# A change to a kernel

A Trainium2 kernel in raw Bass. Each change is traced through the code before it is run; then its result is given, and at the end why.

## The inputs

From the reference program:

~~~python
D_MODEL = 1024
BATCH = 1
SEQ = 1024
DEPTH = 1
BRANCH_WIDTH = D_MODEL // 2
N_BRANCHES = 3
GM_CHUNK = 128
GM_GROUPS = 8
GM_GROUP_DIM = BRANCH_WIDTH // GM_GROUPS
DN_HEADS = 4
DN_HEAD_DIM = BRANCH_WIDTH // DN_HEADS
DN_CHUNK = 64
CONV_WIDTH = 4
SB_HEADS = 8
SB_HEAD_DIM = BRANCH_WIDTH // SB_HEADS
SB_BLOCK = 128
D_FF = 4 * D_MODEL
NORM_EPS = 1e-6
PROJ_SIZES = (BRANCH_WIDTH, BRANCH_WIDTH, BRANCH_WIDTH, BRANCH_WIDTH, BRANCH_WIDTH, BRANCH_WIDTH, DN_HEADS, DN_HEADS, BRANCH_WIDTH, BRANCH_WIDTH, BRANCH_WIDTH, N_BRANCHES * D_MODEL)
P_IN = 9 * BRANCH_WIDTH + 2 * DN_HEADS + N_BRANCHES * D_MODEL
kernel_name = "hybrid_gated_gmlp_deltanet_stickbreaking"
_drawn_inputs = setup_inputs
def setup_inputs(seed: int = 0) -> dict:
    key = jax.random.key(seed)
    ks = jax.random.split(key, 16)
    f32 = jnp.float32
    nrm = lambda k, shp: jax.random.normal(k, shp, f32)
    x = nrm(ks[0], (BATCH, SEQ, D_MODEL))
    norm_g = 1.0 + 0.05 * nrm(ks[1], (DEPTH, 4, D_MODEL))
    w_in = nrm(ks[2], (DEPTH, D_MODEL, P_IN)) * D_MODEL ** -0.5
    b_in = 0.01 * nrm(ks[3], (DEPTH, P_IN))
    sgu_ln_g = 1.0 + 0.05 * nrm(ks[4], (DEPTH, BRANCH_WIDTH))
    sgu_ln_b = 0.01 * nrm(ks[5], (DEPTH, BRANCH_WIDTH))
    w_spatial = nrm(ks[6], (DEPTH, GM_GROUPS, GM_CHUNK, GM_CHUNK)) * GM_CHUNK ** -0.5
    b_spatial = 1.0 + 0.05 * nrm(ks[7], (DEPTH, GM_GROUPS, GM_CHUNK))
    conv_w = nrm(ks[8], (DEPTH, CONV_WIDTH, 3 * BRANCH_WIDTH)) * CONV_WIDTH ** -0.5
    a_log = jnp.log(jax.random.uniform(ks[9], (DEPTH, DN_HEADS), f32, 1.0, 16.0))
    dt = jnp.exp(jax.random.uniform(ks[10], (DEPTH, DN_HEADS), f32, float(np.log(1e-3)), float(np.log(1e-1))))
    dt_bias = dt + jnp.log(-jnp.expm1(-dt))
    dn_norm_g = 1.0 + 0.05 * nrm(ks[11], (DEPTH, DN_HEAD_DIM))
    w_branch = nrm(ks[12], (DEPTH, N_BRANCHES, BRANCH_WIDTH, D_MODEL)) * BRANCH_WIDTH ** -0.5
    w_out = nrm(ks[13], (DEPTH, D_MODEL, D_MODEL)) * D_MODEL ** -0.5
    w_ff1 = nrm(ks[14], (DEPTH, D_MODEL, D_FF)) * D_MODEL ** -0.5
    w_ff2 = nrm(ks[15], (DEPTH, D_FF, D_MODEL)) * D_FF ** -0.5
    return {"x": x, "norm_g": norm_g, "w_in": w_in, "b_in": b_in,
            "sgu_ln_g": sgu_ln_g, "sgu_ln_b": sgu_ln_b, "w_spatial": w_spatial, "b_spatial": b_spatial,
            "conv_w": conv_w, "a_log": a_log, "dt_bias": dt_bias, "dn_norm_g": dn_norm_g,
            "w_branch": w_branch, "w_out": w_out, "w_ff1": w_ff1, "w_ff2": w_ff2}
def setup_inputs(seed=0):
    import zlib
    import numpy as np
    out = dict(_drawn_inputs(seed))
    spreads = {}
    factors = {'b_in': 4.605, 'sgu_ln_g': 4.056, 'sgu_ln_b': 8.0, 'b_spatial': 2.834, 'dn_norm_g': 2.815}
    for name, (base, spread) in spreads.items():
        noise = np.random.default_rng([zlib.crc32(name.encode()), seed]).standard_normal(out[name].shape)
        drawn = base * np.exp(spread * noise) if base else spread * noise
        out[name] = jnp.asarray(drawn.astype(out[name].dtype))
    for name, factor in factors.items():
        out[name] = (out[name] * factor).astype(out[name].dtype)
    return out
~~~

## The kernel

This version passes the check below. Parts that the changes do not touch are left out, as marked.

~~~python
import concourse.bass as bass
from concourse import mybir
from contextlib import ExitStack
import numpy as np
P = 128
D = 1024
S = 1024
KT = D // P
HALF = 512
BW = 512
EPS = 1e-6
NCH = S // P
# ... lines 13 to 21 left out
N_ST = 12
# ... lines 23 to 45 left out
def hybrid_decoder_layer(nc, xT, w_stream, w_bd, w_spT, cols_in, consts_in, outT):
# ... lines 47 to 54 left out
    qT = nc.dram_tensor("hidden_quarters", (7, 16, P, HALF), f32, kind="Internal").ap()
# ... lines 56 to 62 left out
    with top:
# ... lines 64 to 173 left out
        with outer:
# ... lines 175 to 177 left out
            sum_x1 = sb("sum_x1", [P, S])
            c_sq = [sb("c_sq", [P, HALF]), consts[:, C_LEV:C_LEV + 4, :].rearrange("p n c -> p (n c)")]
            f_t = [sb(f"f_t{s}", [P, HALF]) for s in range(2)]
# ... lines 181 to 198 left out
        root_out, root_x1, n_sq = sum_sq, sum_x1, f_t
# ... lines 200 to 227 left out
        gw_load, gu_load = sem("gw_load"), sem("gu_load")
# ... lines 229 to 236 left out
        dn_tt, dn_b = ([sem(f"{n}{g}") for g in range(2)] for n in ("dn_tt", "dn_b"))
# ... lines 238 to 242 left out
        z_ready, b_ready, keep_ready, p_ready, a_raw, a_ready = (
            sem(n) for n in ("z_ready", "b_ready", "keep_ready", "p_ready", "a_raw", "a_ready"))
        turned, at_read, av_done, av_read, masks_set = (
            sem(n) for n in ("turned", "at_read", "av_done", "av_read", "masks_set"))
        y_stored = [sem(f"y_stored{T}") for T in range(2)]
        g_load = [sem(f"g_load{r}") for r in range(2)]
# ... lines 249 to 252 left out
        g_masked = sem("g_masked")
        y1_ld, yc_ld = [sem(f"y1_ld{r}") for r in range(2)], [sem(f"yc_ld{k}") for k in range(4)]
        y1_hr, ya_hr, yc_hr = sem("y1_hr"), sem("ya_hr"), sem("yc_hr")
        y_lr = [sem(n) for n in ("y1_lr", "ya_lr", "yc_lr")]
        gate_ld = [sem(f"gate_ld{s}") for s in range(2)]
        gate_sig = [sem(f"gate_sig{s}") for s in range(2)]
        first_raw, x_first, first_up, first_low = g_load, gw_load, g_masked, g_root
        m_added, mh_ready, ml_ready = sem("m_added"), sem("mh_ready"), sem("ml_ready")
        x_ld = x1_back = x_in
        x1_st = [sem(f"x1_st{h}") for h in range(2)]
        o_sq, o_added, o_total, o_ln, o_root = (sem(n) for n in ("o_sq", "o_added", "o_total", "o_ln", "o_root"))
        c_scaled, x1_ready, c_squared, c_added, c_hi, c_lo = (
            sem(n) for n in ("c_scaled", "x1_ready", "c_squared", "c_added", "c_hi", "c_lo"))
        c_total, c_ln, c_root = sem("c_total"), sem("c_ln"), sem("c_root")
        f_sqr, f_hr, f_lr = sem("f_sqr"), sem("f_hr"), sem("f_lr")
        e_sq, e_added, e_total, e_ln, e_root = (sem(n) for n in ("e_sq", "e_added", "e_total", "e_ln", "e_root"))
        st_mm, st_hi, st_lo, st_sum, st_copy, st_add, st_f = z_ready, b_ready, keep_ready, p_ready, turned, av_done, a_ready
        MM0, HI0, LO0, SUM0, COPY0, ADD0, F0 = 96, 96, 96, 96, 96, 1 + 48, 96
# ... lines 271 to 277 stand in the diff
        old_ld, old_st, OLD0, old_sum, OLDSUM0 = yc_ld[2], yc_ld[3], 16, masks_set, 7
        c_up, c_low, CUP0 = hi_ready[0], lo_ready[0], 64
        ev_a, ev_d = bank_read
        e_scaled, out_ready, out_st = sem("e_scaled"), sem("out_ready"), sem("out_st")
        def tile_of(t, k):
            return t[:, ds(k, 1), :].rearrange("p k s -> p (k s)")
        def settle(eng):
            eng.sem_inc(apart, 1)
        def end_phase(eng, k):
            eng.drain().then_inc(phase, 1)
            eng.wait_ge(phase, 5 * k)
        def leave_phase(pe):
            pe.drain().then_inc(phase, 1)
        def load_weights(sp, n, s, back=0):
            sp.wait_ge(lo_ready[s], n)
            sp.dma_start(w_raw[s][:], w_stream[n - back, s]).then_inc(raw_loaded[s], 16)
        def split_hi(act, n, s, free=False):
            act.wait_ge(raw_loaded[s], 16 * n + 16)
# ... lines 296 to 322 left out
        def product_half(pe, n, s, hf, a_hi, a_lo, fills, ready=None):
# ... lines 324 to 347 left out
        def take_projection(act, n, s, hf, func, shift=0):
# ... lines 349 to 354 left out
        def store_projection(sp, n, s, early=False, shift=0):
# ... lines 356 to 363 left out
        def sp_block(sp, n, s, early=False):
# ... lines 365 to 404 left out
        class Beside:
            def __init__(self, n0, weights, funcs):
                self.n0, self.funcs, self.slot, self.at, self.sum = n0, funcs, 0, 0, 0.0
                self.weights, self.total, self.split = weights, 32 * len(funcs), 0
            def steps(self):
# ... lines 410 to 412 left out
                out = range(self.at, end)
                self.at = end
# ... lines 415 to 432 left out
        def dve_beside(dve, b, lag=0):
            b.steps()
            end = b.at if b.at == b.total else b.at - lag
# ... lines 436 to 488 left out
        for m in range(N_ST):
            SEQ += ([(m + 1, 1)] if m + 1 < N_ST else []) + [(m, 4), (m, 3)]
            SEQ += [(m + 1, p) for p in (2, 6, 5, 7)] if m + 1 < N_ST else []
        MM = {mp: MM0 + i + 1 for i, mp in enumerate(SEQ)}
# ... lines 493 to 495 left out
        EVENTS = {"11": 1, "22": 2, "21": 3, "12": 4}
# ... lines 497 to 499 left out
        def quarter(p, lower):
            a = act_lo if lower else act_hi
            if p in (5, 7, 4):
                return (q_lo if lower else q_hi)[(5, 7, 4).index(p)][:]
# ... lines 504 to 506 left out
        QP = {1: 0, 2: 1, 3: 2, 4: 3, 5: 4, 6: 5, 7: 6}
        PLACES = [[(0, 0), (2, 0), (4, 0), (6, 0), (0, 1), (2, 1), (4, 1)], [(1, 0), (3, 0), (5, 0), (1, 1), (3, 1), (5, 1), (6, 1)]]
        ROLES = {"11": 0, "22": 1, "21": 2, "12": 3, "t1": 4, "t2": 5, "t4": 6, "t3": 3}
        QUARTERS = {"11": 1, "21": 2, "22": 3, "t1": 5, "t3": 7, "t2": 6, "t4": 4}
        SUMS = {"t1": 1, "t3": 2, "t2": 3, "t4": 4}
        def mixed_half(b, hf):
            return mixed[:, b, HALF * hf:HALF * hf + HALF]
        def place(m, role):
            return mixed_half(*PLACES[m % 2][ROLES[role]])
# ... lines 516 to 520 left out
        SUM_OF = {c: SUM0 + 4 * N_ST + 1 + sum(x[0] in (5, 6, 7, 3) for x in CH[:c]) for c in range(N_CH) if CH[c][0] in (5, 6, 7, 3)}
# ... lines 522 to 525 left out
        at, users, counts = 0, [None] * 4, list(WLD0)
        for c, (p, np_, kq) in enumerate(CH):
            wide = 2 if p in (5, 7, 3) else 1
            at += at % 2 if wide == 2 else 0
            HALVES[c] = [(at + j) % 4 for j in range(wide)]
# ... lines 531 to 537 left out
            at += wide
# ... lines 539 to 542 left out
        def weight_slot(c, lower):
            j = c % 4
            return (w_lo if lower else w_hi)[j // 2][:, 4 * (j % 2):4 * (j % 2) + 4, :]
        def temp(c):
            p, np_, kq = CH[c]
            return mixed_half(2 * kq + 1, 0) if p == 5 else c_sq[kq % 2][:, 0:HALF]
        def temp_before(c):
            p, np_, kq = CH[c]
            same = [x for x in range(c) if CH[x][0] in (6, 7, 3) and CH[x][2] % 2 == kq % 2]
            return same[-1] if same else None
        def weight_source(c):
            return temp(c) if c in SUM_OF else raw_half(HALVES[c][0])
        def cell(p, kq, lower):
            if p in (2, 6, 4):
                return ((q_lo if lower else q_hi)[kq] if kq < 3 else (y_lo if lower else y_hi))[:]
            a = act_lo if lower else act_hi
            return a[:, 4 * (kq % 2):4 * (kq % 2) + 4, half_of(kq // 2)]
        def chain_bank(np_):
# ... lines 561 to 568 stand in the diff
        PREP.update({20 + j: [40 + j] for j in range(8)})
        for c in range(29, 37):
            PREP.setdefault(c, []).extend([48 + 2 * (c - 29), 49 + 2 * (c - 29)])
        PREP.update({c: [64 + 2 * (c - 57), 65 + 2 * (c - 57)] for c in range(57, 65)})
        PREP.update({65 + j: [80 + j] for j in range(16)})
# ... lines 574 to 585 stand in the diff
        SQUARES += [(7, 0, 97)] + [(2 * np_, 1, 101 + 4 * np_) for np_ in range(4)]
        FINISH = {100: 0, 101: 1, 103: 2, 104: 3, 106: 4, 107: 5, 109: 6, 110: 7}
        def st_source(m, s):
            g, t = 1 + m // 4, m % 4
            return w_stream[40 + 8 * g + 2 * s + t // 2, t % 2]
        def half_of(hf):
            return slice(HALF * hf, HALF * hf + HALF)
        def half_pass(n0):
            return [(b, n0 + b // 2, b % 2) for b in range(8)]
        def half_product(pe, n, s, hf, a_hi, a_lo, fills, ready=None):
            pe.wait_ge(lo_ready[s], n + 1)
            pe.wait_ge(bank_read[s], 1 + fills)
            t = half_of(hf)
            for k in range(KT):
                if ready is not None:
                    pe.wait_ge(*ready(k))
                nc.tensor.matmul(g_bank[s][:], w_hi[s][:, k, :], a_hi[:, k, t], start=(k == 0), stop=False)
                nc.tensor.matmul(g_bank[s][:], w_hi[s][:, k, :], a_lo[:, k, t], start=False, stop=False)
# ... lines 604 to 615 left out
        def _(sp):
# ... lines 617 to 632 left out
            for one in (*stored, dn_yst, *dn_taken, *y_stored, at_read, av_done, ml_ready, f_lr):
# ... lines 634 to 693 left out
            def load_v(r):
                sp.dma_start(g_v[:, 2 * r:2 * r + 2, :], pT[ROW_V[r]:ROW_V[r] + 2].rearrange("k p s -> p k s")).then_inc(g_load[r], 16)
# ... lines 696 to 703 left out
            for i in range(4):
                for b in range(6):
                    n, s = PAIR_DN + 3 * i + b // 2, b % 2
                    load_weights(sp, n + 1, s, back=-dn_shift(n + 1))
                    if b == 4 and i < 3:
                        for g in range(2):
                            sp.wait_ge(dn_taken[g], 1 + dn_use(i, DN_STAGES.index(f"y{N_LEV - 1}")))
# ... lines 711 to 770 left out
            def load_x1(r):
                hf, q = divmod(r, 4)
                t = half_of(hf)
                sp.dma_start(x_end[:, 2 * q:2 * q + 2, t], x1T[2 * q:2 * q + 2, :, t].rearrange("k p s -> p k s")).then_inc(x1_back[r], 16)
# ... lines 775 to 779 left out
                n = PAIR_OUT + 2 + r
                load_x(r)
                stream(n, n + 1, 0 if n < PAIR_OUT + 4 else 4)
            def store_hidden(e, row, hf):
                sp.wait_ge(f_sqr, e + 1)
                sp.dma_start(fT[row, :, half_of(hf)], f_t[e % 2][:]).then_inc(f_st[e % 2], 16)
            def load_st(m, s):
                sp.wait_ge(lo_ready[s], PAIR_ST + m)
                if m:
                    sp.wait_ge(st_sum, SUM0 + 4 * m)
                sp.dma_start(w_raw[s][:], st_source(m, s)).then_inc(raw_loaded[s], 16)
            for hf in range(2):
                for b, n, s in half_pass(PAIR_FF + 4 * hf):
                    store_hidden(8 * hf + b, b, hf)
                    if n + 2 < PAIR_ST:
                        load_weights(sp, n + 2, s, back=4 if n + 2 < PAIR_FF + 4 else 8)
                    elif n + 2 == PAIR_ST:
# ... lines 797 to 806 stand in the diff
                else:
                    for v in range(2):
                        sp.wait_ge(f_st[v], FST0[v] + 16 * 8)
                    sp.wait_ge(t_lo, TLO0 + 16)
                for h, (row, hf) in enumerate(((t, 0), (t, 1), (4 + t, 0), (4 + t, 1))):
                    sp.dma_start(ring(h)[0], fT[row, :, half_of(hf)]).then_inc(old_ld, 16)
            def store_old(t):
                sp.wait_ge(old_sum, OLDSUM0 + 4 * t + 4)
                for h, p in enumerate((5, 7, 4, 6)):
                    sp.dma_start(qT[QP[p], t], ring(h)[0]).then_inc(old_st, 16)
            def load_quarter(u):
                p, j = PHASES[u // 16], u % 16
                at, h, n = ring(u)
# ... lines 820 to 832 stand in the diff
                p, np_, kq = CH[c]
                if c < 4:
                    sp.wait_ge(lo_ready[1], PAIR_ST + N_ST)
                    sp.wait_ge(st_sum, SUM0 + 4 * N_ST)
                    sp.wait_ge(lo_ready[0], PAIR_ST + N_ST)
                for x in NEEDS[c]:
                    sp.wait_ge(*((st_sum, SUM_OF[x]) if x in SUM_OF else (c_low, CUP0 + x + 1)))
                w = [w_stream[44 + 8 * kq + np_, s] for s in range(2)]
                k1, k2 = slice(0, HALF), slice(HALF, 2 * HALF)
                if p == 5:
                    sp.dma_start(w_raw[HALVES[c][0] // 2][:], w[1]).then_inc(w_ld[HALVES[c][0]], 16)
                    return
                one = w[0][:, k1] if p in (1, 6, 7) else w[0][:, k2] if p in (2, 3) else w[1][:, k2]
                sp.dma_start(raw_half(HALVES[c][0]), one).then_inc(w_ld[HALVES[c][0]], 16)
                if p == 7:
                    sp.dma_start(raw_half(HALVES[c][1]), w[1][:, k1]).then_inc(w_ld[HALVES[c][1]], 16)
                if p == 3:
# ... lines 850 to 854 left out
            for i in range(len(SEQ) + 2):
                now, late = late, []
                m, p = SEQ[i - 1] if 0 < i <= len(SEQ) else (0, 0)
                if p in EVENT_AT and p != 3:
                    late.append((m, EVENT_AT[p]))
                for one in now:
                    store_event(*one)
                if i == 2:
                    for s in range(2):
                        load_st(1, s)
                if p in (4, 3) and m + 2 < N_ST:
                    load_st(m + 2, 0 if p == 4 else 1)
                if p == 4 and 1 <= m < N_ST - 1:
                    for c in ("t1", "t3", "t2"):
                        store_sum(m - 1, c)
                if p == 3 and 1 <= m < N_ST - 1:
                    store_sum(m - 1, "t4")
                if p == 7 and m % 2 == 1 and m <= 7:
# ... lines 873 to 896 stand in the diff
                sp.dma_start(x_end[:, 2 * q:2 * q + 2, t], x1T[2 * q:2 * q + 2, :, t].rearrange("k p s -> p k s")).then_inc(x1_back[r], 16)
            for c in range(-1, N_CH):
                while last_raw + 1 < N_CH and last_raw + 1 <= c + 5 and all(used_at(x) <= c for x in NEEDS[last_raw + 1]):
                    last_raw += 1
                    load_raw(last_raw)
                while last_quarter + 1 < 112 and LO_SLOT.get(ring_before(last_quarter + 1), -1) <= c:
                    last_quarter += 1
                    load_quarter(last_quarter)
                if 9 <= c < 17 and c % 2 == 0:
                    store_sum(N_ST - 1, ("t1", "t3", "t2", "t4")[(c - 10) // 2])
                x = c + 3
# ... lines 908 to 919 stand in the diff
                    sp.dma_start(outT[k, :, half_of(hf)], mixed[:, k, half_of(hf)]).then_inc(out_st, 16)
            sp.wait_ge(out_st, 16 * 2 * KT)
        @block.scalar
        def _(act):
            exp_ln_tables()
            act.wait_ge(g_loaded, 16)
            def root0(hf):
                t = slice(HALF * hf, HALF * hf + HALF)
                act.wait_ge(x_ss, hf + 1)
                nc.scalar.activation(rstd0[:, t], d_bank[hf][:], ACT.Ln, scale=1.0 / D, bias=eps).then_inc(x_ln, 1)
                act.wait_ge(x_ln, hf + 1)
                nc.scalar.activation(rstd0[:, t], rstd0[:, t], ACT.Exp, scale=-0.5).then_inc(x_root, 1)
            for hf in range(2):
                t = slice(HALF * hf, HALF * hf + HALF)
                for k in range(KT):
                    if hf == 0 and k in (0, 2, 3):
                        first_hi(act, max(0, k - 2), 1 if k else 0)
# ... lines 937 to 1155 left out
            def take_x1(hf, k):
# ... lines 1157 to 1163 left out
                act.dma_start(x1T[k, :, t], mixed[:, k, t]).then_inc(x1_st[hf], 16)
# ... lines 1165 to 1180 left out
            def square_hidden(e):
                act.wait_ge(bank_read[e % 2], 1 + FILLS_OUT + PAIR_FF - PAIR_OUT + e // 2 + 1)
                nc.scalar.activation(f_t[e % 2][:], f_t[e % 2][:], ACT.Square).then_inc(f_sqr, 1)
            def square_event(m, c):
                act.wait_ge(st_f, F0 + 4 * m + EVENTS[c])
                nc.scalar.activation(place(m, c), place(m, c), ACT.Square).then_inc(f_sqr, 1)
# ... lines 1187 to 1192 left out
            def later_upper(m, p):
                act.wait_ge(st_sum, SUM0 + 4 * m + {5: 1, 7: 2, 6: 3, 3: 4}[p])
                if m:
                    act.wait_ge(st_mm, MM[m - 1, p])
                elif p == 5:
                    act.wait_ge(blk_done[1], PAIR_ST)
                hi, lo, k = W_OF[p]
                nc.scalar.activation(hi[:, k:k + 4, :], s_t[{5: 0, 7: 1, 6: 2, 3: 0}[p]][:, 0:HALF].rearrange("p (k c) -> p k c", c=P), ACT.Copy).then_inc(st_hi, 1)
            def fourth_upper(m):
                act.wait_ge(raw_loaded[1], 16 * (PAIR_ST + m) + 16)
                act.wait_ge(*((st_mm, MM[m - 1, 4]) if m else (blk_done[1], PAIR_ST)))
                nc.scalar.activation(w_hi[1][:, 4:8, :], w_raw[1][:, HALF:2 * HALF].rearrange("p (k c) -> p k c", c=P), ACT.Copy).then_inc(hi_ready[1], 1)
            def first_upper(m):
                act.wait_ge(raw_loaded[0], 16 * (PAIR_ST + m) + 16)
                act.wait_ge(*((st_mm, MM[m - 1, 2]) if m else (blk_done[0], PAIR_ST)))
                nc.scalar.activation(w_hi[0][:], w_raw[0][:].rearrange("p (k c) -> p k c", k=KT), ACT.Copy).then_inc(hi_ready[0], 1)
            def copy_product(m, p):
                act.wait_ge(st_mm, MM[m, p])
                if m:
                    act.wait_ge(st_add, ADD0 + 3 * (m - 1) + ADDS[{1: "11", 6: "12", 7: "22"}[p]])
                nc.scalar.activation({1: p_first, 6: p_second, 7: p_third}[p], z_bank[m % 2][:], ACT.Copy).then_inc(st_copy, 1)
# ... lines 1214 to 1220 stand in the diff
                    act.wait_ge(st_mm, MM[N_ST - 1, 3])
                else:
                    act.wait_ge(st_mm, MM0 + 84 + LAST_USE[p] + j // 4 + 1)
                nc.scalar.activation(cell(p, j // 4, 0)[:, j % 4, :], at, ACT.Copy).then_inc(f_hr, 1)
            def chunk_upper(c):
                act.wait_ge(st_mm, MM0 + 84 + c - 3 if c >= 4 else MM[N_ST - 1, (1, 2, 5, 4)[c]])
                if c in SUM_OF:
                    act.wait_ge(st_sum, SUM_OF[c])
                else:
                    for h, n in LOADED[c]:
                        act.wait_ge(w_ld[h], n)
                nc.scalar.activation(weight_slot(c, 0), weight_source(c).rearrange("p (k c) -> p k c", c=P), ACT.Copy).then_inc(c_up, 1)
            def square_out(i):
                b, hf, slot = SQUARES[i]
                if i == 0:
                    act.wait_ge(f_lr, 1 + 96)
                if i >= 2:
                    act.wait_ge(e_added, 1 + i - 1)
                if hf and b % 2 == 0:
                    act.wait_ge(ev_d, EV0 + 12 + b // 2 + 1)
                elif hf:
                    act.wait_ge(ev_d, EV0 + 12)
                elif b % 2:
# ... lines 1244 to 1246 left out
                nc.scalar.activation(n_sq[i % 2][:], mixed_half(b, hf), ACT.Square).then_inc(e_sq, 1)
            for hf in range(2):
                for b, n, s in half_pass(PAIR_FF + 4 * hf):
# ... lines 1250 to 1258 left out
                    elif b == 6:
                        first_upper(0)
                    square_hidden(8 * hf + b)
                    if hf:
                        if b == 0:
                            act.wait_ge(c_lo, 2 * KT)
                            for v in range(2):
                                act.wait_ge(x1_st[v], 16 * KT)
# ... lines 1267 to 1274 left out
            for i in range(len(SEQ) + 1):
                now, late = late, []
                m, p = SEQ[i - 1] if i else (0, 0)
                more = m + 1 < N_ST
# ... lines 1279 to 1294 left out
                    first_upper(m + 1)
                if p == 5 and more:
                    later_upper(m + 1, 6)
                    later_upper(m + 1, 5)
                if p == 7 and more:
                    later_upper(m + 1, 7)
                if p == 4 and more:
                    fourth_upper(m + 1)
                if p == 3 and more:
                    later_upper(m + 1, 3)
                if (m, p) == (N_ST - 1, 4):
                    chunk_upper(0)
                    chunk_upper(1)
                for u in FRONT.get((m, p), []):
                    quarter_upper(u)
            for c in range(N_CH):
                if c and CH[c - 1][2] == 3 and CH[c - 1][0] in (1, 5, 4):
# ... lines 1312 to 1322 stand in the diff
                    chunk_upper(c + 2)
                for u in PREP.get(c, []):
                    quarter_upper(u)
                if c == 1:
                    square_event(N_ST - 1, "12")
                for i, (b, hf, slot) in enumerate(SQUARES):
                    if slot == c:
                        square_out(i)
                if c == 99:
                    inverse_norm(act, 0, root_out, e_total, e_ln, e_root)
            square_out(15)
            inverse_norm(act, 1, root_out, e_total, e_ln, e_root)
        @block.tensor
        def _(pe):
            pe.wait_ge(ones_set, 1)
            for n in range(WARM):
                nc.tensor.matmul(c_bank[:, 0:P], ones[:], ones[:], start=True, stop=True)
# ... lines 1340 to 1474 left out
            for i in range(4):
                for x, name in enumerate(DN_STAGES):
                    for g in range(2):
# ... lines 1478 to 1486 left out
                        if name[0] == "x":
                            pe.wait_ge(dn_b[g], (N_LEV - 1) * i + int(name[1:]))
                        for m in range(4):
# ... lines 1490 to 1493 left out
                            elif name == "qk":
                                last = nc.tensor.matmul(o, chunk(d_x[1], n), chunk(d_q, n), start=True, stop=True)
                            elif name == "kT":
                                last = nc.tensor.transpose(o, chunk(d_x[1], n), ident)
                            elif name == "vT":
                                last = nc.tensor.transpose(o, chunk(d_x[2], n), ident)
                            elif name[0] == "t":
                                last = nc.tensor.transpose(o, d_TT[:, n, :], ident)
                            elif name[0] == "x":
                                last = nc.tensor.matmul(o, d_B[:, n, :], d_T[:, n, :], start=True, stop=True)
                            elif name[0] == "y":
# ... lines 1505 to 1597 left out
            for hf in range(2):
                for b, n, s in half_pass(PAIR_FF + 4 * hf):
                    half_product(pe, n, s, hf, act_hi, act_lo, FILLS_OUT + n - PAIR_OUT,
                                 ready=(lambda k: (c_lo, KT * hf + k + 1)) if b == 0 else None)
                    if b == 0:
                        total_of(pe, hf, sum_x1, (c_added, 1 + 8 * hf + 8), c_total)
                        if hf == 0:
                            total_of(pe, 1, sum_sq, (o_added, 1 + 16), o_total)
            def seventh(m, p):
# ... lines 1607 to 1613 left out
                if p == 1 and m >= 2:
                    pe.wait_ge(st_f, F0 + 4 * (m - 2) + EVENTS["21"])
# ... lines 1616 to 1631 left out
                last.then_inc(st_mm, 1)
            for m, p in SEQ:
                seventh(m, p)
            for c, (p, np_, kq) in enumerate(CH):
                pe.wait_ge(c_low, CUP0 + c + 1)
                if np_ == 0:
                    pe.wait_ge(f_lr, 1 + U0[p] + 4 * kq + 4)
                if kq == 0:
                    if p == 1:
                        pe.wait_ge(*((st_f, F0 + 4 * (8 + np_) + EVENTS["21"]) if np_ >= 2 else (bank_read[np_], 1 + FILLS_F2)))
                    elif p == 2:
                        pe.wait_ge(*((ev_d, EV0 + np_ - 1) if np_ >= 2 else (st_add, ADD0 + 3 * N_ST)))
                    elif p == 5:
                        pe.wait_ge(*((ev_a, EV0 + 4 + np_ - 1) if np_ >= 2 else (ev_d, EV0 + 3 + np_)))
                    elif p == 6:
                        pe.wait_ge(ev_a, EV0 + np_ + 1)
                    elif p == 7:
                        pe.wait_ge(ev_d, EV0 + 4 + np_ + 1)
                    elif p == 4:
# ... lines 1651 to 1660 left out
                last.then_inc(st_mm, 1)
# ... lines 1662 to 1668 left out
        def _(dve):
# ... lines 1670 to 1715 left out
            for n in range(1, N_PRE):
                for s in range(2):
                    for hf in range(2):
# ... lines 1719 to 1723 left out
                        elif (s, hf) == (0, 0):
# ... lines 1725 to 1805 left out
            for X in range(-LEAD, 4 * NBK + 2):
                if X >= 2 and (X - 2) % NBK in LAST_OF:
                    i, x = divmod(X - 2, NBK)
                    take_y(i, LAST_OF.index(x))
# ... lines 1810 to 1874 left out
            for i in range(4):
                nxt = i < 3
                for x, name in enumerate(DN_STAGES):
                    for g in range(2):
# ... lines 1879 to 1886 left out
                        elif name == "qk":
                            nc.vector.tensor_tensor(d_qk[:, c, :], p3, d_dt[:, c, :], ALU.mult).then_inc(dn_taken[g], 1)
                        elif name == "kT":
                            nc.vector.tensor_tensor(d_kb[:, c, :], p3, per_row(bd_egc, i, c), ALU.mult)
                            nc.vector.tensor_tensor(d_kt[:, c, :], p3, d_tail[:, c, None].broadcast_to([P, 4, P]), ALU.mult).then_inc(dn_taken[g], 1)
                        elif name == "vT":
# ... lines 1893 to 1933 left out
            dve.wait_ge(g_load[0], 32)
            nc.vector.tensor_tensor(g_sum[:], g_v[:, 0, :], g_v[:, 1, :], ALU.add).then_inc(g_added, 1)
            dve.wait_ge(g_load[1], 32)
# ... lines 1937 to 2023 left out
            nc.vector.memset(sum_x1[:], 0.0).then_inc(c_added, 1)
# ... lines 2025 to 2033 left out
            def split_x1(hf, k):
# ... lines 2035 to 2038 left out
                nc.vector.tensor_tensor(sum_x1[:, t], sum_x1[:, t], c_sq[c % 2][:, 0:HALF], ALU.add).then_inc(c_added, 1)
# ... lines 2040 to 2059 left out
            def ff_root(e, hf):
                if e >= 2:
                    dve.wait_ge(f_st[e % 2], FST0[e % 2] + 16 * (e // 2))
                nc.vector.scalar_tensor_tensor(f_t[e % 2][:], g_bank[e % 2][:], 0.0, root_x1[:, half_of(hf)], ALU.max, ALU.mult).then_inc(bank_read[e % 2], 1)
# ... lines 2064 to 2073 left out
            def sum_lower(kk, p):
                dve.wait_ge(t_hi, THI0 + (12 + kk + 1 if p == 6 else 3 * kk + (5, 7, 4).index(p) + 1))
                k, t = (kk, half_of(0)) if p == 5 else (kk, half_of(1)) if p == 7 else (kk + 4, half_of(0)) if p == 4 else (kk + 4, half_of(1))
                nc.vector.tensor_tensor(quarter(p, 1)[:, kk, :], mixed[:, k, t], quarter(p, 0)[:, kk, :].bitcast(f32), ALU.subtract).then_inc(t_lo, 1)
            def weights_sum(m, p):
# ... lines 2079 to 2085 left out
                elif p == 7:
                    nc.vector.tensor_tensor(s_t[1][:], one[:, 0:HALF], two[:, 0:HALF], ALU.subtract).then_inc(st_sum, 1)
                elif p == 6:
                    dve.wait_ge(st_sum, SUM0 + 4 * m + 1)
                    nc.vector.tensor_tensor(s_t[2][:, 0:HALF], s_t[0][:], one[:, 0:HALF], ALU.subtract).then_inc(st_sum, 1)
                else:
                    dve.wait_ge(st_lo, LO0 + 4 * m + LATER[5])
                    dve.wait_ge(st_sum, SUM0 + 4 * m + 3)
                    nc.vector.tensor_tensor(s_t[0][:], one[:, HALF:2 * HALF], s_t[2][:, 0:HALF], ALU.subtract).then_inc(st_sum, 1)
            def later_lower(m, p):
                dve.wait_ge(st_hi, HI0 + 4 * m + LATER[p])
                dve.wait_ge(st_sum, SUM0 + 4 * m + {5: 1, 7: 2, 6: 3, 3: 4}[p])
                hi, lo, k = W_OF[p]
                nc.vector.tensor_tensor(lo[:, k:k + 4, :], s_t[{5: 0, 7: 1, 6: 2, 3: 0}[p]][:, 0:HALF].rearrange("p (k c) -> p k c", c=P),
                                        hi[:, k:k + 4, :].bitcast(f32), ALU.subtract).then_inc(st_lo, 1)
            def fourth_lower(m):
                dve.wait_ge(hi_ready[1], PAIR_ST + m + 1)
                nc.vector.tensor_tensor(w_lo[1][:, 4:8, :], w_raw[1][:, HALF:2 * HALF].rearrange("p (k c) -> p k c", c=P),
# ... lines 2104 to 2114 stand in the diff
                else:
                    kept, bank_of, done, copied = {"11": (p_first, c_bank, 2, 1), "22": (p_third, o_bank, 5, 7), "12": (p_second, o_bank, 3, 6)}[c]
                    dve.wait_ge(st_mm, MM[m, done])
                    dve.wait_ge(st_copy, COPY0 + 3 * m + COPIES[copied])
                    nc.vector.tensor_tensor(f, kept, bank_of[:], ALU.add).then_inc(st_add, 1)
                    dve.wait_ge(st_add, ADD0 + 3 * m + ADDS[c])
                    whole = f
                nc.vector.scalar_tensor_tensor(f, whole, 0.0, root_x1[:, half_of(int(c[1]) - 1)], ALU.max, ALU.mult).then_inc(st_f, 1)
# ... lines 2123 to 2129 stand in the diff
                nc.vector.tensor_tensor(place(m, c), place(m, one), place(m, two), ALU.subtract).then_inc(h_sum, 1)
            def old_sums(t, half):
                f11, f12, f21, f22 = (ring(h)[0] for h in range(4))
                if half == 0:
                    dve.wait_ge(old_ld, OLD0 + 64 * (t + 1))
                    nc.vector.tensor_tensor(f11, f12, f11, ALU.subtract).then_inc(old_sum, 1)
                    dve.wait_ge(old_sum, OLDSUM0 + 4 * t + 1)
                    nc.vector.tensor_tensor(f12, f22, f12, ALU.subtract).then_inc(old_sum, 1)
                else:
                    dve.wait_ge(old_sum, OLDSUM0 + 4 * t + 2)
                    nc.vector.tensor_tensor(f22, f22, f11, ALU.subtract).then_inc(old_sum, 1)
                    dve.wait_ge(old_sum, OLDSUM0 + 4 * t + 3)
                    nc.vector.tensor_tensor(f21, f21, f22, ALU.subtract).then_inc(old_sum, 1)
            def quarter_lower(u):
                p, j = PHASES[u // 16], u % 16
                dve.wait_ge(f_hr, u + 1)
                at, h, n = ring(u)
                nc.vector.tensor_tensor(cell(p, j // 4, 1)[:, j % 4, :], at, cell(p, j // 4, 0)[:, j % 4, :].bitcast(f32), ALU.subtract).then_inc(f_lr, 1)
            def chunk_lower(c):
                dve.wait_ge(c_up, CUP0 + c + 1)
                if c in SUM_OF:
                    dve.wait_ge(st_sum, SUM_OF[c])
                nc.vector.tensor_tensor(weight_slot(c, 1), weight_source(c).rearrange("p (k c) -> p k c", c=P), weight_slot(c, 0).bitcast(f32),
                                        ALU.subtract).then_inc(c_low, 1)
            def chunk_sum(c):
                p, np_, kq = CH[c]
                for h, n in LOADED[c]:
                    dve.wait_ge(w_ld[h], n)
                one = raw_half(HALVES[c][0])
                if p == 5:
                    if np_:
# ... lines 2161 to 2167 stand in the diff
                past = temp_before(c)
                if past is None:
                    dve.wait_ge(st_lo, LO0 + 4 * N_ST)
                    dve.wait_ge(st_add, ADD0 + 3 * N_ST)
                else:
                    dve.wait_ge(c_low, CUP0 + past + 1)
                    if CH[past][0] == 6:
                        dve.wait_ge(f_st[kq % 2], FST0[kq % 2] + 16 * (8 + 2 * CH[past][1] + CH[past][2] // 2 + 1))
                if p == 6:
                    dve.wait_ge(st_sum, SUM_OF[CI[5, np_, kq]])
                    nc.vector.tensor_tensor(temp(c), temp(CI[5, np_, kq]), one, ALU.subtract).then_inc(st_sum, 1)
                else:
                    nc.vector.tensor_tensor(temp(c), one, raw_half(HALVES[c][1]), ALU.subtract).then_inc(st_sum, 1)
            def take_chunk(c):
                p, np_, kq = CH[c]
                dve.wait_ge(st_mm, MM0 + 84 + c + 1)
                o = chunk_bank(p, np_)[:]
                if p == 2:
                    dve.wait_ge(ev_a, EV0 + np_ + 1)
                    nc.vector.tensor_tensor(mixed_half(2 * np_, 0), mixed_half(2 * np_, 0), o, ALU.add).then_inc(ev_d, 1)
                elif p == 6:
                    dve.wait_ge(ev_a, EV0 + 4 + np_ + 1)
                    nc.vector.tensor_tensor(mixed_half(2 * np_, 1), mixed_half(2 * np_ + 1, 1), o, ALU.add).then_inc(ev_d, 1)
                elif p == 7:
                    dve.wait_ge(ev_d, EV0 + 4 + np_ + 1)
                    nc.vector.tensor_tensor(mixed_half(2 * np_ + 1, 1), mixed_half(2 * np_ + 1, 1), o, ALU.add).then_inc(ev_d, 1)
                else:
                    nc.vector.tensor_tensor(mixed_half(2 * np_, 1), mixed_half(2 * np_, 1), o, ALU.add).then_inc(ev_d, 1)
# ... lines 2196 to 2208 left out
            for hf in range(2):
                for b, n, s in half_pass(PAIR_FF + 4 * hf):
# ... lines 2211 to 2226 left out
                    elif b == 6:
                        split_lo(dve, n + 1, 0)
            for i in range(len(SEQ) + 1):
                m, p = SEQ[i - 1] if i else (0, 0)
                more = m + 1 < N_ST
# ... lines 2232 to 2239 left out
                if p in EVENT_AT:
                    hidden(m, EVENT_AT[p]) if (m, p) != (N_ST - 1, 3) else None
# ... lines 2242 to 2246 left out
                if p == 6 and more:
                    split_lo(dve, PAIR_ST + m + 1, 0)
                    weights_sum(m + 1, 5)
                    weights_sum(m + 1, 7)
                if p == 5 and more:
                    weights_sum(m + 1, 6)
                    later_lower(m + 1, 6)
                    later_lower(m + 1, 5)
                if p == 7 and more:
                    later_lower(m + 1, 7)
                if p == 1 and m:
                    weights_sum(m, 3)
                    if m >= 2:
                        for c in ("t1", "t3", "t2"):
                            hidden_sum(m - 2, c)
                if p == 4 and more:
                    fourth_lower(m + 1)
                    if m:
# ... lines 2265 to 2272 stand in the diff
                    chunk_lower(1)
                for u in FRONT.get((m, p), []):
                    quarter_lower(u)
            for c in range(N_CH):
                if c and CH[c - 1][2] == 3 and CH[c - 1][0] in (2, 6, 7, 3):
# ... lines 2278 to 2283 stand in the diff
                    chunk_sum(c + 3)
                if c + 2 < N_CH:
                    chunk_lower(c + 2)
                for u in PREP.get(c, []):
                    quarter_lower(u)
                if 9 <= c < 17 and c % 2:
                    hidden_sum(N_ST - 1, ("t1", "t3", "t2", "t4")[(c - 9) // 2])
                for i, (b, hf, slot) in enumerate(SQUARES):
                    if slot == c:
                        add_square(i)
                if c in FINISH:
                    if c == 100:
                        dve.wait_ge(e_root, 1)
                    scale_end(0, FINISH[c])
                    add_end(0, FINISH[c])
            take_chunk(N_CH - 1)
            dve.wait_ge(e_root, 2)
            for k in range(KT + 1):
# ... lines 2302 to 2306 left out
        def _(pool):
# ... lines 2308 to 2311 left out
            for i in range(4):
                for lev in range(1, N_LEV):
                    for g in range(2):
                        c = slice(4 * g, 4 * g + 4)
                        if lev == 1:
                            pool.wait_ge(dn_taken[g], 1 + dn_use(i, DN_STAGES.index("gram")))
                        else:
                            pool.wait_ge(dn_prod[g], dn_use(i, DN_STAGES.index(f"x{lev - 1}")))
                        nc.gpsimd.tensor_tensor(d_B[:, c, :], d_at[:, c, :], consts[:, None, C_LEV + lev, :].broadcast_to([P, 4, P]),
                                                ALU.mult).then_inc(dn_b[g], 1)
                    if lev == 1:
                        for g in range(2):
                            c = slice(4 * g, 4 * g + 4)
                            q3 = d_q[:, HALF * g:HALF * g + HALF].rearrange("p (n c) -> p n c", c=P)
                            pool.wait_ge(dn_prod[g], dn_use(i, DN_STAGES.index("qk")))
# ... lines 2327 to 2385 left out
~~~

## The check

Each version is built for the chip and then run in the instruction-level simulator with its race detector on. The run must end, and the outputs must be finite and agree with the reference within bounds. A version can fail by a data race, a semaphore race, a deadlock, NaN or inf, wrong values, a read of memory that it has not written, or a refusal by the build. The simulator fills memory that was never written with NaN and refuses most reads of bytes that still belong to an earlier tile.

## Change 1, to the kernel above

~~~diff
--- before.py
+++ after.py
@@ -271,7 +271,7 @@
         t_scl, t_sum, t_hi, t_lo = dn_scan_mm, dn_scan_ev, g_turned, g_bias
         TSCL0, TSUM0, THI0, TLO0 = 64, 60, 8, 8
         f_st, FST0 = [at_loaded, vT_loaded], (128, 64)
-        q_st, Q0 = dn_b, 24
+        ev_st, EST0, su_st, SST0 = dn_b, 24, g_load, 32
         h_sum, HSUM0 = g_scaled, 4
         r_ld, RLD0 = [dn_loaded, dn_z, dn_rows, gu_load], (192, 64, 128, 32)
         w_ld, WLD0 = [raw_loaded[0], yc_ld[0], raw_loaded[1], yc_ld[1]], (16 * 64, 16, 16 * 64, 16)
@@ -561,8 +561,8 @@
             return (g_bank[0], g_bank[1], z_bank[0], z_bank[1])[np_]
         def chunk_bank(p, np_):
             return chain_bank(np_) if p in (1, 6, 7, 4) else (c_bank, o_bank)[np_ % 2]
-        FRONT = {(N_ST - 1, 2): [0, 1], (N_ST - 1, 6): [2, 3, 4, 5], (N_ST - 1, 7): [6, 7], (N_ST - 1, 4): [8]}
-        PREP = {0: [9], 1: [10, 11, 12], 2: [13, 14, 15]}
+        FRONT = {(N_ST - 2, 3): [0, 1], (N_ST - 1, 2): [2, 3], (N_ST - 1, 6): [4, 5], (N_ST - 1, 5): [6, 7], (N_ST - 1, 7): [8, 9], (N_ST - 1, 4): [10, 11]}
+        PREP = {0: [12, 13], 1: [14, 15]}
         PREP.update({c: [16 + 2 * (c - 4), 17 + 2 * (c - 4)] for c in range(4, 8)})
         PREP.update({c: [24 + c - 8] for c in range(8, 16)})
         PREP.update({16 + j: [32 + 2 * j, 33 + 2 * j] for j in range(4)})
@@ -574,12 +574,17 @@
         PREP.update({81 + j: [96 + j] for j in range(16)})
         LO_SLOT = {u: c for c, us in PREP.items() for u in us}
         def ring(u):
-            h = 2 + u % 2 if u >= 96 else u % 4
+            if u in (14, 15):
+                return place(u - 4, "11"), None, None
+            i = u if u < 14 else u - 2
+            h = 2 + u % 2 if u >= 96 else i % 4
             at = f_t[h][:] if h < 2 else mixed_half(7, h - 2) if u < 16 else sum_x1[:, HALF * (h - 2):HALF * (h - 2) + HALF]
-            n = RLD0[h] + 16 * (u // 4 + 1 if u < 96 else 24 + (u - 96) // 2 + 1)
+            n = RLD0[h] + 16 * (i // 4 + 1 if u < 96 else 23 + (u - 96) // 2 + 1)
             return at, h, n
         def ring_before(u):
-            return u - (2 if u >= 96 else 4)
+            if u >= 96:
+                return u - 2 if u >= 98 else u - 4
+            return u - 4 if u < 14 or u >= 20 else u - 6
         SQUARES = []
         for np_ in range(4):
             SQUARES += ([(2 * np_ - 1, 0, 81 + 4 * np_)] if np_ else []) + [(2 * np_, 0, 81 + 4 * np_), (2 * np_ + 1, 1, 82 + 4 * np_)]
@@ -797,10 +802,10 @@
                         load_st(0, s)
             def store_event(m, c):
                 sp.wait_ge(f_sqr, 16 + 4 * m + EVENTS[c])
-                sp.dma_start(qT[QP[QUARTERS[c]], 4 + m], place(m, c)).then_inc(q_st[m % 2], 16)
+                sp.dma_start(qT[QP[QUARTERS[c]], 4 + m], place(m, c)).then_inc(ev_st[m % 2], 16)
             def store_sum(m, c):
                 sp.wait_ge(h_sum, HSUM0 + 4 * m + SUMS[c])
-                sp.dma_start(qT[QP[QUARTERS[c]], 4 + m], place(m, c)).then_inc(q_st[m % 2], 16)
+                sp.dma_start(qT[QP[QUARTERS[c]], 4 + m], place(m, c)).then_inc(su_st[m % 2], 16)
             def load_old(t):
                 if t:
                     sp.wait_ge(old_st, OLD0 + 64 * t)
@@ -820,13 +825,16 @@
                 if u < 4:
                     sp.wait_ge(old_st, OLD0 + 64 * 4)
                 else:
-                    if u in (18, 19):
+                    if u in (20, 21):
                         sp.wait_ge(st_f, F0 + 4 * N_ST)
                     sp.wait_ge(f_lr, 1 + ring_before(u) + 1)
-                if u in (14, 15):
-                    sp.wait_ge(q_st[u % 2], Q0 + 16 * (42 if u == 14 else 38))
-                if u == 47:
-                    sp.wait_ge(q_st[1], Q0 + 16 * 42)
+                if u == 16:
+                    sp.wait_ge(ev_st[0], EST0 + 16 * 18)
+                if u == 31:
+                    sp.wait_ge(ev_st[1], EST0 + 16 * 18)
+                if u == 46:
+                    for v in range(2):
+                        sp.wait_ge(su_st[v], SST0 + 16 * 24)
                 source = qT[QP[p], j] if j >= 4 or p in (5, 6, 7, 4) else fT[j if p == 1 else 4 + j, :, half_of(1 if p == 3 else 0)]
                 sp.dma_start(at, source).then_inc(r_ld[h], 16)
             def load_raw(c):
@@ -873,24 +881,22 @@
                     load_old((m - 1) // 2)
                 if p == 5 and m % 2 == 1 and 3 <= m <= 9:
                     store_old((m - 3) // 2)
+                if (m, p) == (N_ST - 2, 6):
+                    for u in range(4):
+                        load_quarter(u)
                 if (m, p) == (N_ST - 2, 3):
                     for c in range(4):
                         load_raw(c)
-                    for u in range(4):
-                        load_quarter(u)
-                if (m, p) == (N_ST - 1, 6):
-                    load_quarter(4)
-                    load_quarter(5)
-                if (m, p) == (N_ST - 1, 5):
-                    for u in range(6, 10):
-                        load_quarter(u)
+                if m == N_ST - 1 and p in (2, 6, 5, 7):
+                    for u in range(2):
+                        load_quarter(4 + 2 * (2, 6, 5, 7).index(p) + u)
                 if (m, p) == (N_ST - 1, 7):
                     for c in ("t1", "t3", "t2", "t4"):
                         store_sum(m - 1, c)
                 if (m, p) == (N_ST - 1, 4):
-                    for u in (10, 11):
+                    for u in (12, 13):
                         load_quarter(u)
-            last_quarter, last_raw = 11, 3
+            last_quarter, last_raw = 15, 3
             def load_x1(r):
                 hf, q = divmod(r, 4)
                 t = half_of(hf)
@@ -908,12 +914,12 @@
                 if x in SUM_OF and CH[x][0] == 6:
                     sp.wait_ge(st_sum, SUM_OF[x])
                     sp.dma_start(sT[4 * CH[x][1] + CH[x][2]], temp(x)).then_inc(f_st[CH[x][2] % 2], 16)
-                if c == 96:
-                    sp.wait_ge(st_mm, MM0 + 84 + 96)
-                    for hf in range(2):
-                        sp.wait_ge(x1_st[hf], 16 * KT)
-                    for r in range(8):
-                        load_x1(r)
+                if c >= 96 and c % 2 == 0:
+                    if c == 96:
+                        sp.wait_ge(st_mm, MM0 + 84 + 96)
+                        for hf in range(2):
+                            sp.wait_ge(x1_st[hf], 16 * KT)
+                    load_x1((c - 96) // 2)
             for hf in range(2):
                 for k in range(KT):
                     sp.wait_ge(out_ready, KT * hf + k + 1)
@@ -1214,7 +1220,10 @@
             def quarter_upper(u):
                 p, j = PHASES[u // 16], u % 16
                 at, h, n = ring(u)
-                act.wait_ge(r_ld[h], n)
+                if u in (14, 15):
+                    act.wait_ge(f_sqr, 16 + 4 * (u - 4) + EVENTS["11"])
+                else:
+                    act.wait_ge(r_ld[h], n)
                 if p == 1:
                     act.wait_ge(st_mm, MM[N_ST - 1, (1, 2, 6, 3)[j // 4]])
                 elif p == 2:
@@ -1312,11 +1321,14 @@
                     p, np_, kq = CH[c - 1]
                     act.wait_ge(st_mm, MM0 + 84 + c)
                     if p == 1:
-                        act.wait_ge(q_st[0], Q0 + 16 * 42)
+                        act.wait_ge(ev_st[0], EST0 + 16 * 18)
+                        act.wait_ge(su_st[0], SST0 + 16 * 24)
+                        act.wait_ge(f_lr, 1 + 16)
                     b, hf = {1: (2 * np_, 0), 5: (2 * np_ + 1, 1), 4: (2 * np_ + 1, 0)}[p]
                     if p == 5 and np_ == 0:
-                        act.wait_ge(q_st[1], Q0 + 16 * 42)
+                        act.wait_ge(su_st[1], SST0 + 16 * 24)
                     if p == 4 and np_ == 0:
+                        act.wait_ge(ev_st[1], EST0 + 16 * 18)
                         act.wait_ge(c_low, CUP0 + 64)
                     nc.scalar.activation(mixed_half(b, hf), chunk_bank(p, np_)[:], ACT.Copy).then_inc(ev_a, 1)
                 if c + 2 < N_CH:
@@ -2104,11 +2116,14 @@
                                         w_hi[1][:, 4:8, :].bitcast(f32), ALU.subtract).then_inc(lo_ready[1], 1)
             def hidden(m, c):
                 f = place(m, c)
-                dve.wait_ge(q_st[m % 2], Q0 + 16 * 7 * (m // 2))
                 if m < 2:
                     dve.wait_ge(t_lo, TLO0 + 16)
-                elif c == "12":
+                else:
                     dve.wait_ge(h_sum, HSUM0 + 4 * (m - 2) + 4)
+                    if c == "12":
+                        dve.wait_ge(su_st[m % 2], SST0 + 16 * 4 * (m // 2))
+                    else:
+                        dve.wait_ge(ev_st[m % 2], EST0 + 16 * 3 * (m // 2))
                 if c == "21":
                     dve.wait_ge(st_mm, MM[m, 4])
                     whole = z_bank[m % 2][:]
@@ -2123,7 +2138,7 @@
             def hidden_sum(m, c):
                 if c == "t1":
                     dve.wait_ge(f_sqr, 16 + 4 * m + 4)
-                    dve.wait_ge(q_st[m % 2], Q0 + 16 * 7 * (m // 2))
+                    dve.wait_ge(su_st[m % 2], SST0 + 16 * 4 * (m // 2))
                 else:
                     dve.wait_ge(h_sum, HSUM0 + 4 * m + (3 if c == "t4" else 1))
                 one, two = {"t1": ("12", "11"), "t3": ("22", "12"), "t2": ("22", "t1"), "t4": ("21", "t2")}[c]
@@ -2161,7 +2176,8 @@
                         dve.wait_ge(c_low, CUP0 + CI[5, np_ - 1, kq] + 1)
                         dve.wait_ge(st_sum, SUM_OF[CI[6, np_ - 1, kq]])
                     elif kq == 0:
-                        dve.wait_ge(q_st[1], Q0 + 16 * 42)
+                        dve.wait_ge(ev_st[1], EST0 + 16 * 18)
+                        dve.wait_ge(su_st[1], SST0 + 16 * 24)
                         dve.wait_ge(f_lr, 1 + 16)
                     nc.vector.tensor_tensor(temp(c), one, raw_half(HALVES[c][1]), ALU.add).then_inc(st_sum, 1)
                     return
@@ -2265,8 +2281,11 @@
                         hidden_sum(m - 1, "t4")
                 if p == 3 and more:
                     later_lower(m + 1, 3)
+                if (m, p) == (N_ST - 1, 6):
+                    for c in ("t1", "t3"):
+                        hidden_sum(m - 1, c)
                 if (m, p) == (N_ST - 1, 5):
-                    for c in ("t1", "t3", "t2", "t4"):
+                    for c in ("t2", "t4"):
                         hidden_sum(m - 1, c)
                 if (m, p) == (N_ST - 1, 4):
                     chunk_lower(0)
@@ -2278,6 +2297,7 @@
                     take_chunk(c - 1)
                 if c == 0:
                     hidden(N_ST - 1, "12")
+                if c == 22:
                     dve.wait_ge(st_add, ADD0 + 3 * N_ST)
                     nc.vector.memset(sum_sq[:], 0.0).then_inc(e_added, 1)
                 if c + 3 in SUM_OF:
~~~

### Trace

1. Hunks in order.
 - `ev_st, EST0, su_st, SST0 = dn_b, 24, g_load, 32`: store semaphore split in two.
 - `FRONT`/`PREP`: phase-1 quarters 0 to 15 prepared earlier.
 - `ring`/`ring_before`: quarters 14 and 15 read `place(u - 4, "11")`; later ring slots shift by two.
 - `store_event`/`store_sum`: new semaphores.
 - `load_quarter`: the `st_f` wait moves from u = 18, 19 to 20, 21; store waits change.
 - SP loop: earlier loads; `last_quarter` = 15.
 - `load_x1`: spread over slots 96 to 110.
 - ACT `quarter_upper` and chunk takes: new waits.
 - DVE `hidden`, `hidden_sum`, `chunk_sum`: new waits; sums of m = 10 split over two steps; `memset(sum_sq)` moves to c = 22.

2. Semaphore bases. `dn_b[g]` gets one increment per level from Pool, `(N_LEV - 1)` levels times 4; 24 was the old `Q0`, so it stands. `g_load[r]` ends at 32 by `dve.wait_ge(g_load[0], 32)` and its twin. Counts: stored events 11, 22, 21 give 3 per m and 18 per parity; sums give 4 per m and 24 per parity; 18 + 24 = 42, the old total. These agree.

3. Can an in-flight store of a later m meet a wait early? `hidden(m, "11")` waits for `EST0 + 48 * (m // 2)`, and the events of m are stored only after it. `hidden_sum(m, "t1")` waits for `SST0 + 64 * (m // 2)` before any sum of m exists. Every total is a full one, so the partial-completion warning about DMA semaphores in the Trainium skill (DMA page) does not bite. Closed.

4. Does `hidden(m)` waiting for `h_sum` of m - 2 deadlock DVE on itself? `SEQ` runs (m+1,1), (m,4), (m,3), (m+1,2), (m+1,6), (m+1,5), (m+1,7). Sums t1, t3, t2 of m - 2 come at (m,1), and t4 at (m-1,4), both before (m,2), the product that event "11" needs. For m = 11, t4 of 9 comes at (10,4). The sums of 10 come at (11,6) and (11,5); t1 needs `f_sqr` 60, whose last square follows (10,3) on ACT. No cycle shows.

5. Early loads. u = 0..3 at (10,6) wait for `old_st` 256 above base, whose last store is issued at (9,5). u = 4, 5 at (11,2) wait for lowers 0 and 1, done at (10,3). u = 6, 7 wait for lowers 2, 3 at (11,2); u = 8, 9 for 4, 5 at (11,6); u = 10, 11 for 6, 7 at (11,5); u = 12, 13 for 8, 9 at (11,7). ACT needs `MM[11, 1]`, `MM[11, 2]`, `MM[11, 6]`, all earlier in `SEQ` than their slots. No stall.
 The source of u = 13 is event "11" of m = 9; `hidden(11, "11")` waited for it on DVE before lower 9, which SP awaits. Ordered.

6. Direct quarters 14 and 15 are at mixed halves (0,0) and (1,0). ACT waits for the matching `f_sqr` before reading. The overwriter of (0,0) waits for `f_lr` 17, as does the first p = 5 temporary over (1,0). Closed.

7. Ring counts. h = 0 gets u = 0, 4, 8, 12, then 18 (i = 16, fifth load). h = 2 gets 2, 6, 10, then 16 (i = 14, fourth). `n` for 16 is base + 16 * 4: agrees. At u = 95, i = 93, h = 1. Slots 2 and 3 hold 23 loads each before 96, and `n` for 96 is 24. `ring_before(96)` = 92 with i = 90, h = 2. Counts agree.

8. Which loads first write `sum_x1`? `at` is `sum_x1` when h >= 2 and u >= 16. Formerly u = 16, 17 had h = 0, 1 (`f_t`), and 18, 19 were the first into `sum_x1`, guarded by `st_f` >= F0 + 48. Now u = 16 has i = 14, h = 2: `sum_x1[:, 0:512]`. u = 17 has i = 15, h = 3: `sum_x1[:, 512:1024]`. The guard reads `if u in (20, 21)`, the second use of those halves. Quarters 16 and 17 therefore have no `st_f` wait.

9. Does `sum_x1` still have readers? `root_x1` is `sum_x1`, and `hidden` computes `... whole, 0.0, root_x1[:, half_of(int(c[1]) - 1)]`. "11" and "21" read half 0; "22" and "12" read half 1. The last reader is `hidden(N_ST - 1, "12")`, on DVE at chunk slot c = 0.

10. Are 16 and 17 ordered behind it some other way? In `for c in range(-1, N_CH)`, `LO_SLOT.get(ring_before(16), -1)` asks for 10 and `ring_before(17)` is 11. Both are in `FRONT`, not `PREP`, so the default -1 lets both load at c = -1.
 Their waits are `f_lr` >= 1 + 11 and 1 + 12, plus `ev_st[0]` at 18 stores for u = 16. Lowers 10 and 11 are in FRONT slot (11,4). On DVE that precedes c = 0, where `hidden(11, "12")` stands and still needs `MM[11, 3]`.
 For u = 16, half 0's last reader `hidden(11, "21")` runs at (11,4) ahead of the FRONT loop, so lowers 10 and 11 cover it. For u = 17 nothing covers "12".

11. Could an earlier SP wait cover it? The event "12" is not stored (`p != 3`), so SP's last event wait is "21" of m = 11. The `ev_st[0]` wait concerns even m. `load_raw` calls at c = -1 wait only for chunks used by slot -1; the body of `used_at` is left out, but DVE lowers chunks 0 and 1 in slot (11,4) and chunk 2 at slot 0, after `hidden`. Sums of m = 11 are stored from slot 10. No printed SP wait reaches st_f F0 + 48. The DMA of 17 and the DVE read of half 1 stay unordered; the write would also change the scale of that event if it landed first.

12. Remaining places. u = 31 (p = 2, j = 15) waits for `ev_st[1]`; u = 46 waits for both `su_st` totals before sums 10 and 11 of phase 5. `load_x1` gives r = 0..7 for c = 96..110, after the one-time waits. The later `memset` of `sum_sq` at c = 22 precedes the first square at slot 81. Nothing else fails.

13. Weighing. Bookkeeping and progress hold; the misplaced guard leaves the load of quarter 17 into `sum_x1[:, 512:1024]` unordered with `hidden(11, "12")`. The missing order holds on every schedule, so the race detector should report it; wrong values are possible but come second. Forecast: data race.

Verdict before the run: it fails with a data race (chance of passing: 5 in 100).

### Result

The version failed with a data race.

~~~text
RaceCondition: Single-core race (core 0)
READ(sum_x1) without proper synchronization with prior op WRITE(sum_x1) that updates gu_load to 96, but this READ only waited on gu_load >= 80. The prior op is SDMA packets on HWDGE queue of SP (qSPDynamicHW) engines 0,1,2,3,4,5,6,7,8,9,10,11,12,13,14,15 (#467 on engine 0).
Prior Instruction I-1104 :  SP DMACopy wait:S[f_lr]>=13 out=[dt.float32@sum_x1_set+512:[[1024, 128], [1, 512]]] in=[dt.float32@hidden_set+655360:[[1024, 128], [1, 512]]] queue=qSPDynamicHW mode=Copy oob_is_err=True cce_op=AluOpType.bypass single_packet=False ant_dge_precooked=True  update:S[gu_load]+=16
Current Instruction I-18274 : DVE TensorScalarPtr wait:S[av_done]>=85 out=[dt.float32@mixed_set+1536:[[8192, 128], [1, 512]]] in=[dt.float32@mixed_set+1536:[[8192, 128], [1, 512]], 0, dt.float32@sum_x1_set+512:[[1024, 128], [1, 512]]] op0=AluOpType.max reverse0=False op1=AluOpType.mult reverse1=False apply_transpose=False is_tensor_scalar_addr=False is_scalar_tensor_tensor=True is_tensor_tensor_scan=False negate_second_output=False  update:S[a_ready]++1
~~~

## Trying a fix

Steps 8 to 11 found it: the write bringing `gu_load` to 96 is quarter 17, sent after `f_lr` >= 13; DVE's read, having waited only for 80, is `hidden(N_ST - 1, "12")`. The `st_f` guard must move from quarters 20, 21 to 16, 17, the first users of `sum_x1`.

~~~diff
--- before.py
+++ after.py
@@ -826,5 +826,5 @@
                     sp.wait_ge(old_st, OLD0 + 64 * 4)
                 else:
-                    if u in (20, 21):
+                    if u in (16, 17):
                         sp.wait_ge(st_f, F0 + 4 * N_ST)
                     sp.wait_ge(f_lr, 1 + ring_before(u) + 1)
~~~

`st_f` >= F0 + 48 is reached only after all four events of m = 11 have read `sum_x1`, so both loads come after them. SP now stops at c = -1 until DVE slot 0. That event needs 20 odd sum stores, issued by (10,3), and the first chunks and quarters 12, 13 are already requested, so no deadlock shows. A later fault hidden by the first is the remaining risk, and seems small. Chance of passing: 87 in 100.

The patched version passed the check.

The pass confirms that moving the `st_f` wait to quarters 16 and 17 cures the fault and uncovers no further one in the simulator; the patched version was not run on a chip. The early start of both loads before `hidden(N_ST - 1, "12")` is given up. Quarter 16 likely needs no such wait, so `u == 17` alone is another possible guard; that was not tried.

## Why change 1 failed

A load into a reused buffer has to wait for that buffer's last reader when, as here, another engine reads it: the Trainium skill's overview says that engines run in parallel and only semaphores order them. Before the change, the `st_f` wait at quarters 18 and 19 gave that order. A chip could be harmed, since the quarter can overwrite the scale before the event reads it (not run).

The trace in hindsight. The forecast was right. Steps 8 to 10 decided it, and they hold. Step 11 leaned on the left-out body of `used_at`, step 4 on the left-out ACT lines that place the squares, and step 10 on the left-out table `EVENT_AT`; the message settles the pair u = 17 against "12". The clearing of u = 16 is not settled by the message, which names half 1 only, nor by the patched version, which guards both quarters. Step 12's naming of phases for u = 31 and 46 rests on left-out `PHASES`. Step 1 is too broad: quarters 4 and 5 keep their preparation slot (11,6). Step 2 reads the end of `g_load` from a wait for at least 32, which does not show that nothing raises it later; whether the left-out lines do cannot be read here, and for the simulator the pass supports the base. What steps 3 to 7 and 12 cleared is supported for the simulator by the patched version, which differs from the failing one in one line.

To carry over. When a change renumbers ring slots, recompute which load first enters each reused buffer, and check that each of those loads is ordered after that buffer's old readers, by the guard or by another wait.
